# A change to a kernel

A Trainium2 kernel in raw Bass. Each change is traced through the code before it is run; then its result is given, and at the end why.

## The inputs

From the reference program:

~~~python
D_MODEL = 1024
BATCH = 1
SEQ = 128
DEPTH = 2
DEC_BATCH = 1
DEC_SEQ = 512
PAST_LEN = 128
GRID_W = 64
HEAD_DIM = 64
BRANCH_W = 256
N_BRANCH = 4
CHUNK = 128
GMLP_GROUPS = 4
CONV_W = 31
RWKV_HEADS = 4
N_DIR = 2
DECAY_LORA = 64
ICL_LORA = 64
GATE_LORA = 128
ATT_HEADS = 4
KV_HEADS = 2
Q_PER_KV = ATT_HEADS // KV_HEADS
WINDOW = 128
BLOCK = 128
ROPE_BASE = 10000.0
ATT_SCALE = HEAD_DIM ** -0.5
NEG_INF = -1e30
N_GROUPS = 4
EXPERTS_PER_GROUP = 4
N_EXPERTS = N_GROUPS * EXPERTS_PER_GROUP
TOP_K = 2
EXPERT_FF = 256
N_MOD = 6
RMS_EPS = 1e-6
LN_EPS = 1e-5
GN_EPS = 64e-5
SPLIT_SIZES = (BRANCH_W, BRANCH_W, BRANCH_W, BRANCH_W, BRANCH_W, BRANCH_W, BRANCH_W, N_DIR * DECAY_LORA, N_DIR * ICL_LORA, GATE_LORA, ATT_HEADS * HEAD_DIM, KV_HEADS * HEAD_DIM, KV_HEADS * HEAD_DIM)
IN_COLS = sum(SPLIT_SIZES)
kernel_name = 'hybrid_prefix_diffusion_step'
~~~

The reference program's inputs, by name, type and shape:

~~~text
x_prompt: float32 [1, 128, 1024]
x_sample: float32 [1, 512, 1024]
cache_k: float32 [1, 2, 128, 2, 64]
cache_v: float32 [1, 2, 128, 2, 64]
state_rwkv: float32 [1, 2, 2, 4, 64, 64]
c: float32 [1, 1024]
c_ctx: float32 [1024]
norm1_g: float32 [2, 1024]
norm2_g: float32 [2, 1024]
final_norm_g: float32 [1024]
w_mod: float32 [2, 1024, 6144]
b_mod: float32 [2, 6144]
w_in: float32 [2, 1024, 2688]
gmlp_ln_g: float32 [2, 256]
gmlp_ws: float32 [2, 4, 128, 128]
gmlp_bs: float32 [2, 4, 128]
conv_w: float32 [2, 31, 256]
conv_b: float32 [2, 256]
conv_ln_g: float32 [2, 256]
conv_ln_b: float32 [2, 256]
rwkv_w0: float32 [2, 2, 256]
rwkv_w2: float32 [2, 2, 64, 256]
rwkv_a0: float32 [2, 2, 256]
rwkv_a2: float32 [2, 2, 64, 256]
rwkv_g2: float32 [2, 128, 256]
rwkv_kk: float32 [2, 256]
rwkv_ka: float32 [2, 256]
rwkv_rk: float32 [2, 4, 64]
rwkv_lnx_g: float32 [2, 256]
rwkv_lnx_b: float32 [2, 256]
attn_sink: float32 [2, 4]
w_gate: float32 [2, 1024, 4096]
b_gate: float32 [2, 4096]
w_branch: float32 [2, 4, 256, 1024]
w_out: float32 [2, 1024, 1024]
w_rg: float32 [2, 1024, 4]
b_rg: float32 [2, 4]
w_re: float32 [2, 1024, 16]
b_re: float32 [2, 16]
w_e_gate: float32 [2, 16, 1024, 256]
w_e_up: float32 [2, 16, 1024, 256]
w_e_down: float32 [2, 16, 256, 1024]
~~~

## The kernel

This version passes the check below. Parts that the changes do not touch are left out, as marked.

~~~python
from contextlib import ExitStack
import numpy as np
import concourse.bass as bass
from concourse import mybir
F32 = mybir.dt.float32
F32R = mybir.dt.float32r
ALU = mybir.AluOpType
ACT = mybir.ActivationFunctionType
AX = mybir.AxisListType
P = 128
D = 1024
DEPTH = 2
KT = D // P
NB = 5
LAT = NB - 1
TOK = NB * P
W = 256
FT = W // P
HD = 64
# ... lines 20 to 24 left out
OUTS = LINE - 2 * PAD
LAT_OUT = P + PAD
EG = NE // 4
LEVELS = 7
SLOT = KT * 512
# ... lines 30 to 35 left out
SLOTS_MOD, SLOTS_IN, SLOTS_BEHIND, SLOTS_BACK, SLOTS_OUT = 4, 6, 16, KT, 2
AT_IN = SLOTS_MOD
AT_BEHIND = AT_IN + SLOTS_IN
AT_BACK = AT_BEHIND + SLOTS_BEHIND
AT_OUT = AT_BACK + SLOTS_BACK
SLOTS = AT_OUT + SLOTS_OUT
RING = 2
HALF = TOK // 2
PIECES = KT * 4 * 2
STAGES = 4
STEPS = [(0, 0), (1, 4), (2, 3), (3, 2), (4, 1)]
GMLP_PARTS, CONV_PARTS, LN_PARTS, ATT_PARTS, STEP_PARTS = 4, 22, 4, 5, 19
# ... lines 48 to 51 left out
ATT_AT = LN_AT + LN_PARTS
SCAN_AT = ATT_AT + NB * ATT_PARTS
# ... lines 54 to 60 left out
        bank = 6 + n % 2
# ... lines 62 to 74 left out
def closed(n):
    return n + (n < len(PARTS) and PARTS[n][2])
# ... lines 77 to 93 left out
def fields(sizes):
    at, out = 0, {}
    for name, n in sizes:
        out[name] = (at, n)
        at += n
    return out, at
# ... lines 100 to 102 left out
ROWS, NROWS = fields([("gmlp_g", W), ("conv_g", W), ("conv_lb", W), ("w0", 2 * W), ("a0", 2 * W), ("kkw", W), ("ka", W),
                      ("rk", W), ("lnx_g", W), ("lnx_b", W), ("sink", 4), ("br", 20)])
# ... lines 105 to 126 stand in the diff
    "gate_mm": 2 * PIECES, "sig_done": 2 * PIECES, "gates_kept": 16 * PIECES // STAGES,
# ... lines 128 to 131 left out
    **{name: TILES for name in ("tileT_mm", "tile_hi", "tile_split", "gu_half_mm", "gu_mm", "silu_done", "hid_done", "hidT_mm", "hidT_hi", "hidT_split")},
# ... lines 133 to 140 stand in the diff
}
# ... lines 142 to 144 left out
    def value(self, name, k):
        return self.layer * PER[name] + k + (1 if name == "x_done" else 0)
    def next(self, name, n=1):
        self.seen[name] = self.seen.get(name, 0) + n
        return self.value(name, self.seen[name])
# ... lines 150 to 153 left out
def build(nc, a):
    ctx = ExitStack()
    with ctx:
        def sb(name, cols, dt=F32):
            return ctx.enter_context(nc.sbuf_tensor(name, [P, cols], dt))
        def sem(name):
            return ctx.enter_context(nc.semaphore(name))
# ... lines 161 to 164 left out
        brT_mm = sem("brT_mm")
# ... lines 166 to 174 stand in the diff
        dve_chain = sem("dve_chain")
# ... lines 176 to 180 left out
        gb_done = sem("gb_done")
        gelu_done = sem("gelu_done")
        gk_done = sem("gk_done")
        glu_done = sem("glu_done")
        gmlp_mm = sem("gmlp_mm")
        gramB_mm = sem("gramB_mm")
        gramK_mm = sem("gramK_mm")
        hT_act = sem("hT_act")
        hT_dve = sem("hT_dve")
        hT_mm = sem("hT_mm")
        hid_done = sem("hid_done")
        hz_done = sem("hz_done")
# ... lines 193 to 197 left out
        mix_done = sem("mix_done")
# ... lines 199 to 206 stand in the diff
        modc_done = sem("modc_done")
        mrow_done = sem("mrow_done")
        mrow_mm = sem("mrow_mm")
        n_mm = sem("n_mm")
        nl_ready = sem("nl_ready")
        oA_done = sem("oA_done")
        oB_done = sem("oB_done")
# ... lines 214 to 216 left out
        pool_chain = sem("pool_chain")
# ... lines 218 to 221 left out
        qT_done = sem("qT_done")
        qkT_mm = sem("qkT_mm")
        rope_done = sem("rope_done")
# ... lines 225 to 228 left out
        sa_done = sem("sa_done")
        sa_mm = sem("sa_mm")
        scan_ready = sem("scan_ready")
# ... lines 232 to 243 left out
        step_done = sem("step_done")
        step_mm = sem("step_mm")
        t_done = sem("t_done")
        tc_done = sem("tc_done")
# ... lines 248 to 251 left out
        u_done = sem("u_done")
        u_mm = sem("u_mm")
# ... lines 254 to 260 left out
        wout_mm = sem("wout_mm")
# ... lines 262 to 269 stand in the diff
        y_mm = sem("y_mm")
# ... lines 271 to 278 stand in the diff
        tile_stored = [sem(f"tile{i}_stored") for i in range(2)]
# ... lines 280 to 305 left out
        Xt = sb("x", NB * D)
# ... lines 307 to 309 left out
        ring = sb("ring", RING * SLOT)
        arena_at = next_at()
        arena = sb("arena", 20480)
# ... lines 313 to 317 left out
        scanb = sb("scan_masks", NSCANB)
# ... lines 319 to 322 left out
        ps = ctx.enter_context(nc.psum_tensor("ps", [P, 4096], F32))
        x = Xt[:, :].rearrange("p (b d) -> p b d", b=NB)
        h = Ht[:, :].rearrange("p (k t) -> p k t", k=KT)
        def bank(b, n=512):
            return ps[:, b * 512:b * 512 + n]
# ... lines 328 to 336 left out
        ident = fixed("ident")
# ... lines 338 to 349 left out
        w_lo = split("w_lo", ring_at, RING * SLOT)[:, :]
        hz_hi = split("hz_hi", x_at, KT * TOK)[:, :].rearrange("p (k t) -> p k t", k=KT)
        hz_lo = split("hz_lo", arena_at + 4 * 13312, KT * TOK)[:, :].rearrange("p (k t) -> p k t", k=KT)
        wz_hi = [split("wz_hi0", mbc_at, SLOT // 2)[:, :], split("wz_hi1", arena_at + 4 * 18432, SLOT // 2)[:, :]]
        mix_hi = split("mix_hi", h_at, KT * TOK)[:, :].rearrange("p (k t) -> p k t", k=KT)
        mix_lo = split("mix_lo", arena_at + 4 * 8192, KT * TOK)[:, :].rearrange("p (k t) -> p k t", k=KT)
        wo_hi = [split("wo_hi0", rows_at, SLOT // 2)[:, :], split("wo_hi1", arena_at + 4 * 13440, SLOT // 2)[:, :]]
# ... lines 357 to 380 left out
        pT = arena[:, 2048:4096].rearrange("p (s h q) -> p s h q", s=4, h=4)
# ... lines 382 to 394 stand in the diff
        aa = arena[:, 12416:12416 + 512].rearrange("p (d c) -> p d c", d=2)
        kks = arena[:, 12928:12928 + 512].rearrange("p (d c) -> p d c", d=2)
        rt = mbc_t[:, 0:512].rearrange("p (d c) -> p d c", d=2)
# ... lines 398 to 405 stand in the diff
# ... lines 406 to 417 left out
        S = sb("scan_state", 256)[:, :].rearrange("p (g v) -> p g v", g=4)
        S0 = sb("scan_state_scaled", 256)[:, :].rearrange("p (g v) -> p g v", g=4)
# ... lines 420 to 444 left out
        def half_in(ap, v, first=AT_IN):
            at = (first + v // 2) % RING * SLOT + v % 2 * (SLOT // 2)
            return ap[:, at:at + SLOT // 2]
# ... lines 448 to 454 left out
        def over(ap, at, n):
            v = ap.unsqueeze(at)
            return v.broadcast_to([n if i == at else c for i, c in enumerate(v.shape)])
# ... lines 458 to 550 left out
        def _(pool):
            now = Place()
            pool.dma_start(Xt[:, :], a["x"]).then_inc(x_loaded, 16)
            with pool.Fori(0, DEPTH) as layer:
# ... lines 555 to 574 left out
                pool.sem_inc(waits_settled, 1)
# ... lines 576 to 578 left out
                pool.sem_inc(waits_settled, 1)
                nothing = a["stream"][DEPTH * (SLOTS - SLOTS_BACK):].rearrange("s p (r d) -> (s p r) d", d=D)
                for at in range(0, TILES * P, D):
                    n = min(D, TILES * P - at)
# ... lines 583 to 605 stand in the diff
# ... lines 606 to 609 left out
                pool.sem_inc(waits_settled, 1)
                wbranch = a["wbranch"][pick].rearrange("o p c -> (o p) c")
                pool.dma_start(arena[:, 0:1024], wbranch[:, 0:1024]).then_inc(wb0_loaded, 16)
# ... lines 613 to 637 left out
        def _(pe):
            now = Place()
            def mm(out, lhsT, rhs, start=True, stop=True):
                return nc.tensor.matmul(out, lhsT, rhs, start=start, stop=stop)
# ... lines 642 to 710 left out
            with pe.Fori(0, DEPTH) as layer:
# ... lines 712 to 722 left out
                pe.wait_ge(hz_done, now.next("hz_done"))
# ... lines 724 to 730 stand in the diff
                            if g >= 8 and half == 0:
# ... lines 732 to 753 left out
                pe.wait_ge(glu_done, now.next("glu_done"))
# ... lines 755 to 761 stand in the diff
                for b in range(NB):
# ... lines 763 to 769 stand in the diff
                branch_transposes(zab[:, :, 512:768])
                pe.wait_ge(rope_done, now.next("rope_done"))
                pe.wait_ge(brT_done, now.next("brT_done"))
                for g in range(3):
                    for b in range(NB):
                        src = zd[:, 0] if b == 0 else qkr[:, b]
# ... lines 776 to 821 left out
                for s, blocks in enumerate(STEPS):
# ... lines 823 to 843 left out
# ... lines 844 to 913 stand in the diff
                    ins = mm(ps[:, b * W:(b + 1) * W], lorT[:, 2, b * P:(b + 1) * P], col("g2"))
# ... lines 915 to 941 left out
# ... lines 942 to 948 stand in the diff
                            if g == 4 and half == 0:
# ... lines 950 to 1040 left out
        def _(act):
# ... lines 1042 to 1056 left out
            def h_scaled(b_at, rounded=None):
                for f in range(0, KT, 2):
# ... lines 1059 to 1066 left out
                    ins.then_inc(hT_act, 1)
                    act.wait_ge(hT_mm, now.next("hT_mm"))
            def round_in(v):
                j, u = v // 2, AT_IN + v // 2
                if v % 2 == 0:
# ... lines 1072 to 1078 stand in the diff
                    ins = nc.scalar.copy(brT[:, 2 * n + f, :], ps[:, 2048 + 1024 * f:2048 + 1024 * f + TOK])
                ins.then_inc(brT_done, 1)
            def mod_row_out(i, bk):
                act.wait_ge(mod_mm, now.value("mod_mm", i + 1))
                nc.scalar.copy(mod_row, bank(bk)[0:2, :]).then_inc(mod_rows, 1)
# ... lines 1084 to 1088 left out
            def behind_out(lo, hi):
                for what, i, part, bk in PARTS[lo:hi]:
                    if what == "rows" and part:
                        mod_row_out(i, bk)
                    elif what == "cols":
                        mod_column_out(i, bk)
                    elif what == "gate" and part:
                        f, n = i // 8, i % 8 // 2
                        act.wait_ge(gate_mm, now.value("gate_mm", 2 * (i + 1)))
                        if i >= STAGES:
                            act.wait_ge(gates_kept[i % STAGES], now.value("gates_kept", 16 * (i // STAGES)))
                        A(stage[:, i % STAGES], bank(bk, HALF), ACT.Sigmoid,
                          bias=col("bgate")[:, n * KT + f:n * KT + f + 1]).then_inc(sig_done, 2)
# ... lines 1102 to 1107 left out
            with act.Fori(0, DEPTH) as layer:
# ... lines 1109 to 1137 left out
                A(zl[:, :, 0:128], zl[:, :, 0:128], ACT.Tanh).then_inc(lora_done, 1)
# ... lines 1139 to 1145 stand in the diff
                    ins = nc.scalar.copy(cin[f][:, PAD + P + PAD:PAD + P + PAD + LAT * P], ps[:, 1024 * f + P:1024 * f + TOK])
                ins.then_inc(cin_done, 1)
                behind_out(closed(CONV_AT), closed(LN_AT))
                root(rstd)
                act.wait_ge(cln_done, now.next("cln_done"))
                A(zab[:, :, 512:768], zab[:, :, 512:768], ACT.Silu).then_inc(oB_done, 1)
# ... lines 1152 to 1172 left out
                for s, blocks in enumerate(STEPS):
                    part = SCAN_AT + s * STEP_PARTS
# ... lines 1175 to 1182 left out
                    A(at_.rearrange("p d c -> p (d c)"), bank(3), ACT.Exp)
# ... lines 1184 to 1203 stand in the diff
                def mod_rows_out(to):
                    act.wait_ge(mrow_mm, now.next("mrow_mm"))
                    nc.scalar.copy(to[:, 0, :], ps[:, 2048:3072])
                    nc.scalar.copy(to[:, 1, :], ps[:, 3072:4096]).then_inc(mrow_done, 1)
                def round_out(v):
                    u = AT_OUT + v // 2
                    if v % 2 == 0:
# ... lines 1211 to 1217 stand in the diff
                act.wait_ge(proj_mm, now.value("proj_mm", 4 * KT))
# ... lines 1219 to 1226 left out
                for b in range(NB):
                    act.wait_ge(rows_mm, now.next("rows_mm"))
                    at = 1024 + 1024 * (b % 3)
# ... lines 1230 to 1288 left out
        def _(dve):
# ... lines 1290 to 1303 left out
            def h_scaled(b_at, parts=None):
                for f in range(1, KT, 2):
# ... lines 1306 to 1311 left out
                    ins.then_inc(hT_dve, 1)
                    if parts:
                        dve.wait_ge(hT_dve, now.next("hT_dve"))
                        dve.wait_ge(hT_act, now.next("hT_act"))
                        two = slice(f - 1, f + 1)
                        ins = V.tensor_tensor(parts[1][:, two], h[:, two], parts[0][:, two].bitcast(F32), ALU.subtract)
# ... lines 1318 to 1325 stand in the diff
                dve.wait_ge(mod_scale_done, now.next("mod_scale_done"))
            def layer_stats(src):
# ... lines 1328 to 1331 left out
                dve.sem_inc(waits_settled, 1)
# ... lines 1333 to 1337 left out
# ... lines 1338 to 1348 stand in the diff
                V.tensor_reduce(best, vals, AX.X, ALU.max).then_inc(dve_chain, 1)
                dve.wait_ge(dve_chain, now.next("dve_chain"))
                V.tensor_tensor(t20, vals, over(best, 2, n), ALU.is_equal).then_inc(dve_chain, 1)
# ... lines 1352 to 1360 left out
            with dve.Fori(0, DEPTH) as layer:
# ... lines 1362 to 1399 left out
                for t in range(TAPS):
                    for f in range(FT):
                        src = cin[f][:, t:t + OUTS]
# ... lines 1403 to 1406 left out
                    if t < TAPS - 1:
# ... lines 1408 to 1414 stand in the diff
                                          rstd[:, b:b + 1], ALU.subtract, ALU.mult)
# ... lines 1416 to 1418 left out
                V.tensor_tensor(ob, ob, over(row("conv_g"), 1, NB), ALU.mult).then_inc(dve_chain, 1)
                dve.wait_ge(dve_chain, now.next("dve_chain"))
                V.tensor_tensor(ob, ob, over(row("conv_lb"), 1, NB), ALU.add).then_inc(cln_done, 1)
# ... lines 1422 to 1468 left out
                for s, blocks in enumerate(STEPS):
# ... lines 1470 to 1514 left out
                    V.tensor_tensor(kt_, kt_, bt, ALU.mult).then_inc(dve_chain, 1)
                    dve.wait_ge(dve_chain, now.next("dve_chain"))
                    V.tensor_tensor(bt, bt, aa, ALU.mult).then_inc(tilde_done, 1)
                    for d in range(2):
# ... lines 1519 to 1587 stand in the diff
# ... lines 1588 to 1652 left out
                def add_to_x(g):
# ... lines 1654 to 1656 left out
# ... lines 1657 to 1665 stand in the diff
# ... lines 1666 to 1806 left out
def shape_constants():
# ... lines 1808 to 1811 left out
    half = HD // 4
# ... lines 1813 to 1830 left out
    s_, t_ = t[:, None], t[None, :]
# ... lines 1832 to 1834 left out
        up, before = (s_ <= t_, s_ < t_) if d == 0 else (s_ >= t_, s_ > t_)
# ... lines 1836 to 1841 left out
    scanb = np.zeros((P, NSCANB), np.float32)
    for d in range(2):
# ... lines 1844 to 1859 stand in the diff
# ... lines 1860 to 1899 left out
    fix, scanf, scanb = shape_constants()
# ... lines 1901 to 1923 left out
~~~

## The check

Each version is built for the chip and then run in the instruction-level simulator with its race detector on. The run must end, and the outputs must be finite and agree with the reference within bounds. A version can fail by a data race, a semaphore race, a deadlock, NaN or inf, wrong values, a read of memory that it has not written, or a refusal by the build. The simulator fills memory that was never written with NaN and refuses most reads of bytes that still belong to an earlier tile. The race detector takes semaphore waits and drains, with what follows from them, as order. Queue order serves between TensorE's matmuls and transposes, except in the row-tile case below; on another engine it does not order a compute instruction's write after an earlier compute instruction's read, whatever the distance. It also counts as data races, when nothing orders them, two engines on one PSUM bank and 32-partition quadrant, reads included; two matmuls from different row tiles of one tiling mode into one bank and quadrant; and two Pool instructions in which different Q7 cores both read or both write the same 16 partitions, the cores being counted from each operand's start partition. A wait on an engine's compute instruction covers its earlier compute instructions. Most reads of SBUF or PSUM bytes last written under another tensor's name are refused, padding included.

## Change 1, to the kernel above

~~~diff
--- before.py
+++ after.py
@@ -105,22 +105,24 @@
 FIX, NFIX = fields([("ident", P), ("cos", LAT * HD), ("sin", LAT * HD), ("band", 3 * P), ("iota", 4), ("first_row", NE),
                     ("over_row", NE), ("over_tile", OVER), ("one", 1)])
 SCANF, NSCANF = fields([("incl", 2 * P), ("excl", 2 * P), ("halves", 2)])
-SCANB, NSCANB = fields([("gram", 4 * P), ("lev", (LEVELS - 1) * 2 * P), ("lev0", 4 * P)])
+INNER = LEVELS - 2
+SCANB, NSCANB = fields([("gram", 4 * P), ("lev", INNER * 2 * HD), ("lev0", 4 * HD), ("eye", HD)])
+NLS = 3
 PER = {
     **{name: 1 for name in (
         "pads_zeroed", "keys_ready", "scan_ready", "state_ready", "vn_done", "gmlp_mm", "oA_done",
-        "glu_done", "cin_mm", "cin_done", "cln_done", "conv_done", "convT_mm", "oB_done", "rope_done", "qkT_mm", "qT_done",
+        "glu_done", "cin_done", "cln_done", "conv_done", "oB_done", "rope_done", "qkT_mm", "qT_done",
         "lora_done", "lorT_mm", "lorT_done", "g_mm", "oC_done", "gelu_done", "bsig_done",
         "logits_read", "route_max", "route_exp", "chosen_done", "rank_mm", "slots_done", "over_done", "scale_rows_done")},
     "ssq_done": 1 + NB, "mod_scale_done": 2, "mrow_mm": 4, "mrow_done": 3,
-    "pool_chain": 2, "xn_done": 2 * NB, "hT_mm": KT, "hT_act": KT // 2, "hT_dve": KT // 2,
+    "conv_mm": 2, "pool_chain": 1, "xn_done": 2 * NB, "hT_mm": KT, "hT_act": KT // 2, "hT_dve": KT // 2,
     "brT_mm": 4, "brT_done": 4,
     **{name: NB for name in ("scores_mm", "smax_done", "probs_done", "probsT_mm", "probsT_done", "att_mm", "att_done")},
     **{name: len(STEPS) for name in (
         "wa_mm", "wa_pre", "wa_done", "decay_mm", "exp_done", "tilde_done", "s0_done", "tildeT_mm", "tildeT_act", "tildeT_dve",
-        "gramB_mm", "gramK_mm", "gb_done", "gk_done", "n_mm", "u_mm", "u_done", "sa_mm", "sa_done", "step_mm", "step_done")},
-    **{name: len(STEPS) * (LEVELS - 1) for name in ("nl_ready", "x_mm", "xm_done", "y_mm")},
-    "t_done": len(STEPS) * LEVELS, "xf_done": len(STEPS) * (LEVELS - 2), "tc_done": len(STEPS) * (LEVELS - 1),
+        "gramB_mm", "gramK_mm", "gb_done", "gk_done", "n_mm", "nc_done", "t_done", "u_mm", "u_done", "sa_mm", "sa_done", "step_mm", "step_done")},
+    **{name: len(STEPS) * (INNER + 1) for name in ("x_mm", "xm_done", "yt_mm", "tc_done")},
+    **{name: 2 * len(STEPS) * INNER for name in ("nl_ready", "y_mm", "ttc_done")},
     "var_ready": 5 + len(STEPS), "std_ready": 5 + len(STEPS),
     "slot_loaded": 16 * SLOTS // RING,
     **{name: MODS for name in ("mod_mm", "mod_rows", "modT_mm", "modc_done")},
@@ -133,8 +135,8 @@
     **{name: 3 * TILES for name in ("piece_hi", "piece_split")},
     **{name: 2 * TILES for name in ("down_mm", "down_out")},
     "rows_zeroed": 4 * 16, "rows_sent": 2 * NB * 16, "rows_back": 2 * 16, "first_scaled": NB,
-    "mixhi_done": KT, "mixlo_done": KT, "ohi_done": 2 * SLOTS_OUT, "olo_done": 2 * SLOTS_OUT,
-    "hz_done": 1, "zhi_done": 2 * SLOTS_IN, "zlo_done": 2 * SLOTS_IN,
+    "mixhi_done": KT, "mixlo_done": KT,
+    "hz_done": 1, "whi_done": 2 * (SLOTS_IN + SLOTS_OUT), "wlo_done": 2 * (SLOTS_IN + SLOTS_OUT),
     "x_done": NB,
     "params_loaded": 2 * 16, "x_kept": 16, "cache_out": 2 * 16, "state_stored": 16, "x_back": 16, "wb0_loaded": 16, "wb1_loaded": 16,
     "dve_chain": 241,
@@ -166,9 +168,7 @@
         bsig_done = sem("bsig_done")
         cache_out = sem("cache_out")
         cin_done = sem("cin_done")
-        cin_mm = sem("cin_mm")
         cln_done = sem("cln_done")
-        convT_mm = sem("convT_mm")
         conv_done = sem("conv_done")
         decay_mm = sem("decay_mm")
         down_mm = sem("down_mm")
@@ -199,8 +199,6 @@
         modT_mm = sem("modT_mm")
         mixhi_done = sem("mixhi_done")
         mixlo_done = sem("mixlo_done")
-        ohi_done = sem("ohi_done")
-        olo_done = sem("olo_done")
         mod_mm = sem("mod_mm")
         mod_rows = sem("mod_rows")
         mod_scale_done = sem("mod_scale_done")
@@ -262,8 +260,13 @@
         x_back = sem("x_back")
         x_done = sem("x_done")
         x_kept = sem("x_kept")
+        whi_done = sem("whi_done")
+        wlo_done = sem("wlo_done")
+        conv_mm = sem("conv_mm")
         x_mm = sem("x_mm")
-        xf_done = sem("xf_done")
+        yt_mm = sem("yt_mm")
+        ttc_done = sem("ttc_done")
+        nc_done = sem("nc_done")
         xm_done = sem("xm_done")
         xn_done = sem("xn_done")
         xo_done = sem("xo_done")
@@ -271,8 +274,6 @@
         z_act = sem("z_act")
         z_dve = sem("z_dve")
         z_mm = sem("z_mm")
-        zhi_done = sem("zhi_done")
-        zlo_done = sem("zlo_done")
         waits_settled = sem("waits_settled")
         piece_loaded = [sem(f"piece{i}_loaded") for i in range(RAW)]
         tile_loaded = [sem(f"tile{i}_loaded") for i in range(2)]
@@ -382,13 +383,15 @@
         ropet = mbc_t[:, 0:LAT * 384].rearrange("p (b c) -> p b c", b=LAT)
         gb = Xt[:, 0:2048].rearrange("p (g e t) -> p g e t", g=8, e=2)
         gk = Xt[:, 2048:4096].rearrange("p (g e t) -> p g e t", g=8, e=2)
-        nl = Xt[:, 4096:5120].rearrange("p (g t) -> p g t", g=8)
-        Tc = arena[:, 0:512].rearrange("p (g t) -> p g t", g=8)
-        Xc = arena[:, 512:1024].rearrange("p (g t) -> p g t", g=8)
-        TTc = arena[:, 19840:19840 + 512].rearrange("p (g t) -> p g t", g=8)
+        usa = Xt[:, 4096:5120].rearrange("p (e g v) -> p e g v", e=2, g=8)
+        ub, sa = usa[:, 0], usa[:, 1]
+        T2 = arena[:, 0:1024].rearrange("p (e g t) -> p e g t", e=2, g=8)
+        Tc, TTc = T2[:, 0], T2[:, 1]
         TT = arena[:, 1024:2048].rearrange("p (g t) -> p g t", g=8)
-        Xm = arena[:, 2048:3072].rearrange("p (g t) -> p g t", g=8)
-        ar = arena[:, 3072:5120].rearrange("p (g r e t) -> p g r e t", g=4, r=2, e=2)
+        Xc = arena[:, 2048:2560].rearrange("p (g t) -> p g t", g=8)
+        nb = arena[:, 2560:3072].rearrange("p (g t) -> p g t", g=8)
+        ar = arena[:, 3072:4096].rearrange("p (g e t) -> p g e t", g=4, e=2)
+        nl = [arena[:, at:at + 512].rearrange("p (g t) -> p g t", g=8) for at in (4096, 4608, 19840)]
         bT = arena[:, 10880:10880 + 512].rearrange("p (g t) -> p g t", g=4)
         kT = arena[:, 11392:11392 + 512].rearrange("p (g t) -> p g t", g=4)
         sw = arena[:, 11904:11904 + 512].rearrange("p (d c) -> p d c", d=2)
@@ -398,8 +401,6 @@
         at_ = mbc_t[:, 512:1024].rearrange("p (d c) -> p d c", d=2)
         bt = mbc_t[:, 1024:1536].rearrange("p (d c) -> p d c", d=2)
         kt_ = mbc_t[:, 1536:2048].rearrange("p (d c) -> p d c", d=2)
-        ub = nl[:, 0:4, :].rearrange("p a t -> p (a t)").rearrange("p (g v) -> p g v", g=8)
-        sa = nl[:, 4:8, :].rearrange("p a t -> p (a t)").rearrange("p (g v) -> p g v", g=8)
         y = brT[:, 4:6, :].rearrange("p k t -> p (k t)").rearrange("p (b c) -> p b c", b=NB)
         mrow = mbc_t[:, :].rearrange("p (g d) -> p g d", g=2)
         modc = modc_t[:, :].rearrange("p (j g) -> p j g", g=2)
@@ -583,23 +584,17 @@
                     pool.dma_start(rows_dram[at:at + n], nothing[0:n]).then_inc(rows_zeroed, 16)
                 pool.wait_ge(brT_done, now.next("brT_done", 3))
                 pool.sem_inc(waits_settled, 1)
-                nc.gpsimd.memset(Xm, 0.0).then_inc(pool_chain, 1)
-                pool.wait_ge(pool_chain, now.next("pool_chain"))
-                pool.sem_inc(waits_settled, 1)
-                nc.gpsimd.memset(ar[0:64, :, 1], 0.0)
-                nc.gpsimd.memset(ar[64:128, :, 0], 0.0).then_inc(scan_ready, 1)
+                nc.gpsimd.memset(TT, 0.0).then_inc(scan_ready, 1)
                 pool.wait_ge(constants_loaded, 3 * 16)
                 for s, blocks in enumerate(STEPS):
-                    pool.wait_ge(gb_done, now.next("gb_done"))
-                    for lev in range(LEVELS - 1):
-                        if lev:
-                            pool.wait_ge(x_mm, now.next("x_mm"))
-                        for d in range(2):
-                            o = SCANB["lev"][0] + (lev * 2 + d) * P
-                            ins = nc.gpsimd.tensor_tensor(nl[:, 4 * d:4 * d + 4], gb[:, 4 * d:4 * d + 4, 0, :],
-                                                          over(scanb[:, o:o + P], 1, 4), ALU.mult)
-                        ins.then_inc(nl_ready, 1)
-                    pool.wait_ge(x_mm, now.next("x_mm"))
+                    pool.wait_ge(nc_done, now.next("nc_done"))
+                    for lev in range(INNER):
+                        if lev >= NLS:
+                            pool.wait_ge(x_mm, now.value("x_mm", s * (INNER + 1) + lev - NLS + 1))
+                        o = SCANB["lev"][0] + lev * 2 * HD
+                        masks = scanb[:, o:o + 2 * HD].rearrange("p (d t) -> p d t", d=2)
+                        nc.gpsimd.tensor_tensor(nl[lev % NLS].rearrange("p (d h) t -> p d h t", d=2), nb.rearrange("p (d h) t -> p d h t", d=2),
+                                                over(masks, 2, 4), ALU.mult).then_inc(nl_ready, 2)
                     if s == 0:
                         pool.wait_ge(state_ready, now.next("state_ready"))
                         pool.sem_inc(waits_settled, 1)
@@ -724,7 +719,7 @@
                 for j in range(SLOTS_IN):
                     n = 512 if j < SLOTS_IN - 1 else P
                     for half in range(2):
-                        pe.wait_ge(zlo_done, now.next("zlo_done"))
+                        pe.wait_ge(wlo_done, now.next("wlo_done"))
                         w_parts = [t.rearrange("p (k c) -> p k c", k=4)[:, :, 0:n] for t in (wz_hi[half], half_in(w_lo, 2 * j + half))]
                         for b in range(NB):
                             g = j * NB + b
@@ -755,7 +750,7 @@
                 for f in range(FT):
                     for b in range(NB):
                         ins = transpose(ps[:, 1024 * f + b * P:1024 * f + (b + 1) * P], zab[:, b, 512 + f * P:512 + (f + 1) * P])
-                ins.then_inc(cin_mm, 1)
+                ins.then_inc(conv_mm, 1)
                 pe.wait_ge(brT_done, now.next("brT_done"))
                 behind(closed(CONV_AT), closed(LN_AT))
                 pe.wait_ge(conv_done, now.next("conv_done"))
@@ -763,7 +758,7 @@
                     at = 0 if b == 0 else LAT_OUT + (b - 1) * P
                     for f in range(FT):
                         ins = transpose(ps[:, b * W + f * P:b * W + (f + 1) * P], cacc[f][:, at:at + P])
-                ins.then_inc(convT_mm, 1)
+                ins.then_inc(conv_mm, 1)
                 behind(closed(LN_AT), closed(ATT_AT))
                 pe.wait_ge(oB_done, now.next("oB_done"))
                 banks_left(closed(ATT_AT))
@@ -844,70 +839,98 @@
                     behind(closed(part + 5), closed(part + 6))
                     pe.wait_ge(tildeT_act, now.next("tildeT_act"))
                     pe.wait_ge(tildeT_dve, now.next("tildeT_dve"))
+                    pe.sem_inc(waits_settled, 1)
+                    rows64 = (slice(0, 64), slice(64, P))
+                    for g in range(4):
+                        for r in rows64:
+                            for par, of in enumerate(rows64):
+                                mm(bank(4 + par)[r, g * HD:(g + 1) * HD], ar[of, g, 0, r], bT[of, g, r])
+                    for g in range(4):
+                        for r in rows64:
+                            for par, of in enumerate(rows64):
+                                ins = mm(bank(4 + par)[r, (4 + g) * HD:(5 + g) * HD], bT[of, g, r], ar[of, g, 0, r])
+                    ins.then_inc(n_mm, 1)
                     for half, src, made in ((0, bT, gramB_mm), (2048, kT, gramK_mm)):
                         if made is gramK_mm:
                             banks_left(closed(part + 6))
+                            pe.wait_ge(tc_done, now.value("tc_done", s * (INNER + 1) + 1))
+                            pe.wait_ge(nc_done, now.next("nc_done"))
                         for g in range(4):
-                            for par in range(2):
-                                o = half + (2 * g + par) * 256
-                                ins = mm(ps[:, o:o + 256].rearrange("p (e t) -> p e t", e=2), src[:, g], ar[:, g, par])
+                            for par, of in enumerate(rows64):
+                                o = half + par * 1024 + g * 256
+                                ins = mm(ps[:, o:o + 256].rearrange("p (e t) -> p e t", e=2), src[of, g], ar[of, g])
                         ins.then_inc(made, 1)
                     pe.wait_ge(gb_done, now.next("gb_done"))
-                    for g in range(4):
-                        for par in range(2):
-                            o = (2 * g + par) * P
-                            ins = mm(ps[:, o:o + P], ar[:, g, par, 0, :], bT[:, g])
-                    ins.then_inc(n_mm, 1)
                     pe.wait_ge(gk_done, now.next("gk_done"))
                     behind(closed(part + 6), part + 8)
-                    for lev in range(LEVELS - 1):
-                        pe.wait_ge(t_done, now.next("t_done"))
-                        pe.wait_ge(nl_ready, now.next("nl_ready"))
-                        for g in range(8):
-                            ins = mm(bank(0)[:, g * HD:(g + 1) * HD], nl[:, g], Tc[:, g])
+                    for lev in range(INNER + 1):
+                        pe.wait_ge(tc_done, now.next("tc_done"))
+                        if lev < INNER:
+                            pe.wait_ge(nl_ready, now.next("nl_ready", 2))
+                            pe.sem_inc(waits_settled, 1)
+                            for g in range(8):
+                                for r in rows64:
+                                    ins = mm(bank(0)[r, g * HD:(g + 1) * HD], nl[lev % NLS][r, g], Tc[r, g])
+                        else:
+                            pe.sem_inc(waits_settled, 1)
+                            for g in (0, 4, 1, 5, 2, 6, 3, 7):
+                                early, late = rows64 if g < 4 else rows64[::-1]
+                                ins = mm(bank(0)[late, g * HD:(g + 1) * HD], gb[early, g, 0, late], Tc[early, g])
                         ins.then_inc(x_mm, 1)
                         lo, mid, hi = level_parts(part, lev)
                         behind(lo, mid)
                         pe.wait_ge(xm_done, now.next("xm_done"))
-                        if lev < LEVELS - 2:
+                        if lev:
+                            pe.wait_ge(ttc_done, now.next("ttc_done", 2))
+                        pe.sem_inc(waits_settled, 1)
+                        if lev < INNER:
                             for g in range(8):
-                                mm(bank(2)[:, g * HD:(g + 1) * HD], TT[:, g], Xc[:, g])
-                            pe.wait_ge(xf_done, now.next("xf_done"))
-                            pe.wait_ge(tc_done, now.next("tc_done"))
+                                for r in rows64:
+                                    ins = mm(bank(2)[r, g * HD:(g + 1) * HD], TTc[r, g], Xc[r, g])
+                            ins.then_inc(y_mm, 2)
                             for g in range(8):
-                                ins = mm(bank(3)[:, g * HD:(g + 1) * HD], Xm[:, g], TTc[:, g])
+                                for r in rows64:
+                                    ins = mm(bank(3)[r, g * HD:(g + 1) * HD], Xc[r, g], TTc[r, g])
                         else:
-                            pe.wait_ge(tc_done, now.next("tc_done"))
-                            pe.sem_inc(waits_settled, 1)
-                            for g in range(8):
-                                early, late = (slice(0, 64), slice(64, P)) if g < 4 else (slice(64, P), slice(0, 64))
+                            for g in (0, 4, 1, 5, 2, 6, 3, 7):
+                                early, late = rows64 if g < 4 else rows64[::-1]
                                 ins = mm(bank(3)[early, g * HD:(g + 1) * HD], Xc[late, g], TTc[late, g])
-                        ins.then_inc(y_mm, 1)
+                        ins.then_inc(yt_mm, 1)
                         behind(mid, hi)
                     pe.wait_ge(t_done, now.next("t_done"))
                     pe.wait_ge(s0_done, now.next("s0_done"))
                     def v_of(g8):
                         hd = g8 % 4
                         return zc[:, blocks[g8 // 4], 512 + hd * HD:512 + (hd + 1) * HD]
+                    def by_row_half(at, g):
+                        return bank(at + g % 2)[:, g // 2 * HD:(g // 2 + 1) * HD]
                     for g in range(8):
-                        mm(bank(2)[:, g * HD:(g + 1) * HD], ar[:, g // 2, g % 2, 0, :], S0[:, g // 2], True, False)
-                        ins = mm(bank(2)[:, g * HD:(g + 1) * HD], gk[:, g, 0, :], v_of(g), False, True)
+                        of = rows64[g % 2]
+                        mm(by_row_half(2, g), ar[of, g // 2, 0, :], S0[of, g // 2], g < 2, False)
+                    for g in range(8):
+                        ins = mm(by_row_half(2, g), gk[:, g, 0, :], v_of(g), False, g >= 6)
                     ins.then_inc(u_mm, 1)
+                    for g in range(8):
+                        of = rows64[g % 2]
+                        mm(by_row_half(0, g), ar[of, g // 2, 1, :], S0[of, g // 2], g < 2, False)
+                    for g in range(8):
+                        mm(by_row_half(0, g), gk[:, g, 1, :], v_of(g), False, False)
                     pe.wait_ge(u_done, now.next("u_done"))
                     for g in range(8):
-                        ins = mm(bank(3)[:, g * HD:(g + 1) * HD], TT[:, g], ub[:, g])
+                        ins = mm(bank(2)[:, g * HD:(g + 1) * HD], TT[:, g], ub[:, g])
                     ins.then_inc(sa_mm, 1)
                     pe.wait_ge(sa_done, now.next("sa_done"))
                     for g in range(8):
-                        o = bank(0)[:, g * HD:(g + 1) * HD]
-                        mm(o, ar[:, g // 2, g % 2, 1, :], S0[:, g // 2], True, False)
-                        mm(o, gb[:, g, 1, :], sa[:, g], False, False)
-                        mm(o, gk[:, g, 1, :], v_of(g), False, True)
-                    for g in range(8):
-                        d, par, hd = g // 4, g % 2, g % 4
-                        o = ps[par * 64:(par + 1) * 64, 512 + (g // 2) * HD:512 + (g // 2 + 1) * HD]
-                        mm(o, bt[:, d, hd * HD:(hd + 1) * HD], sa[:, g], True, False)
-                        ins = mm(o, kt_[:, d, hd * HD:(hd + 1) * HD], v_of(g), False, True)
+                        mm(by_row_half(0, g), gb[:, g, 1, :], sa[:, g], False, g >= 6)
+                    for g in range(0, 8, 2):
+                        for way in range(2):
+                            for par in range(2):
+                                d, hd = g // 4, g % 4 + par
+                                o = bank(3)[rows64[par], g // 2 * HD:(g // 2 + 1) * HD]
+                                if way == 0:
+                                    mm(o, bt[:, d, hd * HD:(hd + 1) * HD], sa[:, g + par], True, False)
+                                else:
+                                    ins = mm(o, kt_[:, d, hd * HD:(hd + 1) * HD], v_of(g + par), False, True)
                     ins.then_inc(step_mm, 1)
                 pe.wait_ge(step_done, now.next("step_done", len(STEPS)))
                 for b in range(NB):
@@ -942,7 +965,7 @@
                 pe.wait_ge(mixlo_done, now.next("mixlo_done", KT))
                 for c in range(SLOTS_OUT):
                     for half in range(2):
-                        pe.wait_ge(olo_done, now.next("olo_done"))
+                        pe.wait_ge(wlo_done, now.next("wlo_done"))
                         w_parts = [t.rearrange("p (k c) -> p k c", k=4) for t in (wo_hi[half], half_in(w_lo, 2 * c + half, AT_OUT))]
                         for b in range(NB):
                             g = c * NB + b
@@ -1072,7 +1095,7 @@
                     act.wait_ge(slot_loaded[u % RING], now.load(u))
                 if v >= 2:
                     act.wait_ge(z_mm, now.value("z_mm", 2 * ((j - 1) * NB + (NB if v % 2 else 1))))
-                nc.scalar.copy(wz_hi[v % 2], half_in(ring, v)).then_inc(zhi_done, 1)
+                nc.scalar.copy(wz_hi[v % 2], half_in(ring, v)).then_inc(whi_done, 1)
             def branch_out(n):
                 act.wait_ge(brT_mm, now.next("brT_mm"))
                 for f in range(FT):
@@ -1139,7 +1162,7 @@
                 root(rstd)
                 behind_out(0, closed(CONV_AT))
                 branch_out(0)
-                act.wait_ge(cin_mm, now.next("cin_mm"))
+                act.wait_ge(conv_mm, now.next("conv_mm"))
                 act.wait_ge(pads_zeroed, now.next("pads_zeroed"))
                 for f in range(FT):
                     nc.scalar.copy(cin[f][:, PAD:PAD + P], ps[:, 1024 * f:1024 * f + P])
@@ -1184,20 +1207,23 @@
                     A(gm.rearrange("p g e -> p (g e)"), bank(4, 8), ACT.Exp).then_inc(exp_done, 1)
                     behind_out(part + WA_PARTS, closed(part + 5))
                     act.wait_ge(tildeT_mm, now.next("tildeT_mm"))
-                    for par in range(2):
-                        r = slice(64 * par, 64 * par + 64)
-                        nc.scalar.copy(ar[r, :, par, 0, :], bank(0)[r].rearrange("p (g t) -> p g t", g=4))
+                    nc.scalar.copy(ar[:, :, 0, :], bank(0).rearrange("p (g t) -> p g t", g=4))
                     nc.scalar.copy(bT, bank(2).rearrange("p (g t) -> p g t", g=4)).then_inc(tildeT_act, 1)
-                    behind_out(closed(part + 5), part + 8)
+                    behind_out(closed(part + 5), closed(part + 6))
+                    act.wait_ge(n_mm, now.next("n_mm"))
+                    nc.scalar.copy(nb.rearrange("p (g r) t -> p r g t", r=2),
+                                   ps[:, 2048:3072].rearrange("p (r e g t) -> p r e g t", r=2, e=2, g=4)[:, :, 1]).then_inc(nc_done, 1)
+                    behind_out(closed(part + 6), part + 8)
                     for lev in range(LEVELS - 1):
                         act.wait_ge(x_mm, now.next("x_mm"))
                         nc.scalar.copy(Xc.rearrange("p g t -> p (g t)"), bank(0)).then_inc(xm_done, 1)
                         lo, _, hi = level_parts(part, lev)
                         behind_out(lo, hi)
                     act.wait_ge(u_mm, now.next("u_mm"))
-                    nc.scalar.copy(ub.rearrange("p g v -> p (g v)"), bank(2)).then_inc(u_done, 1)
+                    nc.scalar.copy(ub.rearrange("p (g r) v -> p r g v", r=2),
+                                   ps[:, 1024:2048].rearrange("p (r g v) -> p r g v", r=2, g=8)[:, :, 0:4]).then_inc(u_done, 1)
                     act.wait_ge(sa_mm, now.next("sa_mm"))
-                    nc.scalar.mul(sa.rearrange("p g v -> p (g v)"), bank(3), -1.0).then_inc(sa_done, 1)
+                    nc.scalar.mul(sa.rearrange("p g v -> p (g v)"), bank(2), -1.0).then_inc(sa_done, 1)
                 root(gs2)
                 behind_out(closed(NORM_AT), len(PARTS))
                 branch_out(2)
@@ -1211,7 +1237,7 @@
                         act.wait_ge(slot_loaded[u % RING], now.load(u))
                     if v >= 2:
                         act.wait_ge(wout_mm, now.value("wout_mm", 1 if v == 2 else NB))
-                    nc.scalar.copy(wo_hi[v % 2], half_in(ring, v, AT_OUT)).then_inc(ohi_done, 1)
+                    nc.scalar.copy(wo_hi[v % 2], half_in(ring, v, AT_OUT)).then_inc(whi_done, 1)
                 for f in range(KT):
                     act.wait_ge(mix_done, now.value("mix_done", 4 * (f + 1)))
                     nc.scalar.copy(mix_hi[:, f], mixT[:, f]).then_inc(mixhi_done, 1)
@@ -1318,8 +1344,8 @@
                 if parts:
                     ins.then_inc(hz_done, 1)
             def rest_in(v):
-                dve.wait_ge(zhi_done, now.next("zhi_done"))
-                V.tensor_tensor(half_in(w_lo, v), half_in(ring, v), wz_hi[v % 2].bitcast(F32), ALU.subtract).then_inc(zlo_done, 1)
+                dve.wait_ge(whi_done, now.next("whi_done"))
+                V.tensor_tensor(half_in(w_lo, v), half_in(ring, v), wz_hi[v % 2].bitcast(F32), ALU.subtract).then_inc(wlo_done, 1)
             def mod_scale(s_at, norm):
                 V.scalar_tensor_tensor(A1, modc[:, s_at:s_at + KT, :], 1.0, over(col(norm), 2, 2),
                                                               ALU.add, ALU.mult).then_inc(mod_scale_done, 1)
@@ -1338,11 +1364,12 @@
                 V.tensor_scalar(rstd, var, LN_EPS, None, ALU.add).then_inc(var_ready, 1)
                 inverse_root(rstd)
             def masked_gram(dst, half):
-                for d in range(2):
-                    o = SCANB["gram"][0] + 2 * d * P
-                    ins = V.tensor_tensor(dst[:, 4 * d:4 * d + 4].rearrange("p g e t -> p g (e t)"),
-                                          ps[:, half + 1024 * d:half + 1024 * d + 1024].rearrange("p (g c) -> p g c", g=4),
-                                          over(scanb[:, o:o + 2 * P], 1, 4), ALU.mult)
+                o = SCANB["gram"][0]
+                masks = scanb[:, o:o + 4 * P].rearrange("p (d c) -> p d c", d=2)
+                for r in range(2):
+                    ins = V.tensor_tensor(dst.rearrange("p (d g r) e t -> p d g r (e t)", d=2, r=2)[:, :, :, r],
+                                          ps[:, half + 1024 * r:half + 1024 * r + 1024].rearrange("p (d g c) -> p d g c", d=2, g=2),
+                                          over(masks, 2, 2), ALU.mult)
                 return ins
             def first_max(vals, n, best, onehot):
                 iota = over(fixed("iota")[:, 0:n], 1, NB)
@@ -1408,7 +1435,7 @@
                         ins.then_inc(dve_chain, 1)
                         dve.wait_ge(dve_chain, now.next("dve_chain"))
                 ins.then_inc(conv_done, 1)
-                dve.wait_ge(convT_mm, now.next("convT_mm"))
+                dve.wait_ge(conv_mm, now.value("conv_mm", 2))
                 layer_stats(lambda b: ps[:, b * W:(b + 1) * W])
                 for b in range(NB):
                     ins = V.tensor_scalar(zab[:, b, 512:768], ps[:, b * W:(b + 1) * W], mv[:, 2 * b:2 * b + 1],
@@ -1519,69 +1546,54 @@
                         ins = V.tensor_tensor(S0[:, 2 * d:2 * d + 2], S[:, 2 * d:2 * d + 2], over(gm[:, 2 * d:2 * d + 2, d], 2, HD), ALU.mult)
                     ins.then_inc(s0_done, 1)
                     dve.wait_ge(tildeT_mm, now.next("tildeT_mm"))
-                    for par in range(2):
-                        r = slice(64 * par, 64 * par + 64)
-                        V.tensor_copy(ar[r, :, par, 1, :], bank(1)[r].rearrange("p (g t) -> p g t", g=4))
+                    V.tensor_copy(ar[:, :, 1, :], bank(1).rearrange("p (g t) -> p g t", g=4))
                     V.tensor_copy(kT, bank(3).rearrange("p (g t) -> p g t", g=4)).then_inc(tildeT_dve, 1)
+                    dve.wait_ge(nc_done, now.next("nc_done"))
+                    o, n = SCANB["lev0"]
+                    T16 = T2.rearrange("p e g t -> p (e g) t")
+                    for r in range(2):
+                        ins = V.tensor_tensor(T16.rearrange("p (d g r) t -> p d g r t", d=4, r=2)[:, :, :, r],
+                                              bank(4 + r).rearrange("p (d g t) -> p d g t", d=4, g=2),
+                                              over(scanb[:, o:o + n].rearrange("p (d t) -> p d t", d=4), 2, 2), ALU.mult)
+                    ins.then_inc(dve_chain, 1)
+                    dve.wait_ge(dve_chain, now.next("dve_chain"))
+                    o, n = SCANB["eye"]
+                    V.tensor_tensor(T16, T16, over(scanb[:, o:o + n], 1, 16), ALU.add).then_inc(tc_done, 1)
                     dve.wait_ge(gramB_mm, now.next("gramB_mm"))
                     masked_gram(gb, 0).then_inc(gb_done, 1)
                     dve.wait_ge(gramK_mm, now.next("gramK_mm"))
                     masked_gram(gk, 2048).then_inc(gk_done, 1)
-                    dve.wait_ge(gb_done, now.next("gb_done"))
-                    lv = SCANB["lev0"][0]
+                    dve.wait_ge(tc_done, now.value("tc_done", s * (INNER + 1) + 1))
+                    blocks64 = (slice(0, 64), slice(64, P))
+                    by_problem = [bank(i).rearrange("p (g t) -> p g t", g=8) for i in range(4)]
+                    for lev in range(INNER):
+                        dve.wait_ge(y_mm, now.next("y_mm", 2))
+                        V.tensor_tensor(Tc, Tc, by_problem[2], ALU.subtract).then_inc(tc_done, 1)
+                        dve.wait_ge(yt_mm, now.next("yt_mm"))
+                        V.tensor_tensor(TTc, TTc, by_problem[3], ALU.subtract).then_inc(ttc_done, 2)
+                        dve.wait_ge(tc_done, now.value("tc_done", s * (INNER + 1) + lev + 2))
+                        dve.wait_ge(ttc_done, now.next("ttc_done", 2))
+                    for r in blocks64:
+                        V.tensor_copy(TT[r, :, r], TTc[r])
+                    dve.wait_ge(yt_mm, now.next("yt_mm"))
                     for d in range(2):
-                        V.tensor_tensor(TT[:, 4 * d:4 * d + 4], gb[:, 4 * d:4 * d + 4, 0, :],
-                                        over(scanb[:, lv + (2 + d) * P:lv + (3 + d) * P], 1, 4), ALU.mult)
-                    dve.wait_ge(n_mm, now.next("n_mm"))
-                    blocks64 = (slice(0, 64), slice(64, P))
-                    for r in blocks64:
-                        for d in range(2):
-                            ins = V.tensor_tensor(Tc[r, 4 * d:4 * d + 4], bank(d)[r].rearrange("p (g t) -> p g t", g=4)[:, :, r],
-                                                  over(scanb[r, lv + d * P + r.start:lv + d * P + r.stop], 1, 4), ALU.mult)
-                    ins.then_inc(dve_chain, 1)
-                    dve.wait_ge(dve_chain, now.next("dve_chain"))
-                    V.tensor_tensor(TT, TT, over(ident, 1, 8), ALU.add)
-                    for r in blocks64:
-                        ins = V.tensor_tensor(Tc[r], Tc[r], over(ident[r, r], 1, 8), ALU.add)
+                        early, late = blocks64 if d == 0 else blocks64[::-1]
+                        ins = V.tensor_scalar(TT[early, 4 * d:4 * d + 4, late], by_problem[3][early, 4 * d:4 * d + 4],
+                                              -1.0, None, ALU.mult)
                     ins.then_inc(t_done, 1)
-                    dve.wait_ge(t_done, now.next("t_done"))
-                    for r in blocks64:
-                        ins = V.tensor_copy(TTc[r], TT[r, :, r])
-                    ins.then_inc(tc_done, 1)
-                    for lev in range(LEVELS - 1):
-                        by_problem = [bank(i).rearrange("p (g t) -> p g t", g=8) for i in range(4)]
-                        if lev < LEVELS - 2:
-                            dve.wait_ge(xm_done, now.value("xm_done", s * (LEVELS - 1) + lev + 1))
-                            for r in blocks64:
-                                ins = V.tensor_copy(Xm[r, :, r], Xc[r])
-                            ins.then_inc(xf_done, 1)
-                        dve.wait_ge(y_mm, now.next("y_mm"))
-                        dve.wait_ge(tc_done, now.next("tc_done"))
-                        if lev < LEVELS - 2:
-                            V.tensor_tensor(Tc, Tc, by_problem[2], ALU.subtract)
-                            for r in blocks64:
-                                ins = V.tensor_tensor(TT[r, :, r], TT[r, :, r], by_problem[3][r], ALU.subtract)
-                            ins.then_inc(t_done, 1)
-                            V.tensor_tensor(TTc, TTc, by_problem[3], ALU.subtract).then_inc(tc_done, 1)
-                        else:
-                            for d in range(2):
-                                early, late = blocks64 if d == 0 else blocks64[::-1]
-                                ins = V.tensor_scalar(TT[early, 4 * d:4 * d + 4, late], by_problem[3][early, 4 * d:4 * d + 4],
-                                                      -1.0, None, ALU.mult)
-                            ins.then_inc(t_done, 1)
-                        dve.wait_ge(t_done, now.next("t_done"))
                     dve.wait_ge(step_mm, now.next("step_mm"))
                     for d, blk in enumerate(blocks):
                         first = (s < 3) and not (s == 0 and d == 1)
                         if s == 0 and d == 1:
                             ins.then_inc(dve_chain, 1)
                             dve.wait_ge(dve_chain, now.next("dve_chain"))
-                        src = bank(0)[:, d * W:(d + 1) * W]
+                        src = ps[:, 0:1024].rearrange("p (r d g c) -> p d g r c", r=2, d=4, g=2)[:, d]
+                        to = y[:, blk].rearrange("p (g r c) -> p g r c", g=2, r=2)
                         if first:
-                            ins = V.tensor_copy(y[:, blk], src)
+                            ins = V.tensor_copy(to, src)
                         else:
-                            ins = V.tensor_tensor(y[:, blk], y[:, blk], src, ALU.add)
-                    V.tensor_tensor(S0, S0, bank(1, 256).rearrange("p (g v) -> p g v", g=4), ALU.add).then_inc(dve_chain, 1)
+                            ins = V.tensor_tensor(to, to, src, ALU.add)
+                    V.tensor_tensor(S0, S0, bank(3, 256).rearrange("p (g v) -> p g v", g=4), ALU.add).then_inc(dve_chain, 1)
                     dve.wait_ge(dve_chain, now.next("dve_chain"))
                     dst = state_out if s == 0 else S
                     for d in range(2):
@@ -1657,9 +1669,9 @@
                     dve.wait_ge(dve_chain, now.next("dve_chain"))
                     return V.tensor_tensor(xv, xv, acc, ALU.add)
                 def rest_out(v):
-                    dve.wait_ge(ohi_done, now.next("ohi_done"))
+                    dve.wait_ge(whi_done, now.next("whi_done"))
                     V.tensor_tensor(half_in(w_lo, v, AT_OUT), half_in(ring, v, AT_OUT), wo_hi[v % 2].bitcast(F32),
-                                    ALU.subtract).then_inc(olo_done, 1)
+                                    ALU.subtract).then_inc(wlo_done, 1)
                 dve.wait_ge(modc_done, now.next("modc_done", MODS - SLOTS_MOD))
                 mod_scale(4 * KT, "norm2")
                 rest_out(0)
@@ -1844,16 +1856,19 @@
         strict, incl = (s_ < t_, s_ <= t_) if d == 0 else (s_ > t_, s_ >= t_)
         o = SCANB["gram"][0] + 2 * d * P
         scanb[:, o:o + P], scanb[:, o + P:o + 2 * P] = strict, incl
-        for lev in range(LEVELS):
+        for lev in range(LEVELS - 1):
             m = 1 << lev
-            pair = (s_ // (2 * m) == t_ // (2 * m)) & (s_ // m != t_ // m) & strict
+            pair = ((s_ // (2 * m) == t_ // (2 * m)) & (s_ // m != t_ // m) & strict).astype(np.float32)
+            blocks = lambda v: np.concatenate([v[:64, :64], v[64:, 64:]])
             if lev:
-                o = SCANB["lev"][0] + ((lev - 1) * 2 + d) * P
-                scanb[:, o:o + P] = pair
+                o = SCANB["lev"][0] + ((lev - 1) * 2 + d) * HD
+                scanb[:, o:o + HD] = blocks(pair)
             else:
-                o = SCANB["lev0"][0] + d * P
-                scanb[:, o:o + P] = -pair.T.astype(np.float32)
-                scanb[:, o + 2 * P:o + 3 * P] = -pair.astype(np.float32)
+                o = SCANB["lev0"][0] + d * HD
+                scanb[:, o:o + HD] = -blocks(pair.T)
+                scanb[:, o + 2 * HD:o + 3 * HD] = -blocks(pair)
+    o = SCANB["eye"][0]
+    scanb[:, o:o + HD] = np.concatenate([np.eye(HD)] * 2)
     return fix, scanf, scanb
 def kernel(**inputs):
     import concourse.bacc as bacc
~~~

### Trace

1. Hunks in order.
- Constants: `INNER` = 5, `NLS` = 3. `lev` is 5·2·64 columns, `lev0` 4·64, `eye` 64. `PER` is rewritten for `conv_mm`, `whi_done`, `wlo_done`, `x_mm`, `xm_done`, `yt_mm`, `tc_done`, `nl_ready`, `y_mm`, `ttc_done`, `nc_done`, `t_done`, `pool_chain`.
- Semaphores: declarations follow.
- Buffers: `usa` in Xt; `T2`, `TT`, `Xc`, `nb`, `ar` and three `nl` in arena.
- Pool: memset of `TT`; level masks over `nb` into the `nl` ring.
- PE: `wlo_done`, `conv_mm`, `n_mm` in banks 4/5, grams split by row half, 64-row levels, u/y/state in banks 0 to 3.
- ACT: whole `ar` copy, `nb` copy, `ub`/`sa`.
- DVE: `masked_gram`, T16, levels, y from banks 0/1, state from bank 3.
- Host masks.

2. Arena layout. T2 0:1024, TT 1024:2048, Xc 2048:2560, nb 2560:3072, ar 3072:4096 (4·2·128), nl 4096:4608, 4608:5120, 19840:20352. None overlap, and the arena has 20480 columns. `usa` is 2·8·64 = 1024 in Xt 4096:5120, behind gk at 2048:4096. Clean.

3. Merged semaphores. ACT adds 12 in-rounds and 4 out-rounds to `whi_done`: 16 = 2·(6+2). DVE takes them with `next` in the same order, and so does PE with `wlo_done`. `conv_mm` gets 2 per layer. ACT waits for 1 and DVE for 2. The second increment follows `conv_done`, which DVE gives only after the ACT-made input, so no wait is met by the wrong increment.

4. Per-step counts. `tc_done`: one after the eye add plus five in the loop = 6. PE takes six `next`, and its gramK wait is s·6+1. `yt_mm`: 5+1 from PE, 5+1 waits on DVE. `y_mm` and `ttc_done`: 5·2; PE waits `ttc_done` at levels 1 to 5. `nl_ready`: 5·2, taken at levels 0 to 4. `x_mm`: 6; ACT loops `LEVELS - 1` = 6. `t_done`: 1 and 1. `dve_chain`: one removed from the T set-up, one added, so 241 still holds. `pool_chain` loses exactly the removed use.

5. Could the `nl` ring be overwritten early? Level 3 writes nl[0] after `x_mm` s·6+1, the end of level 0's read. Level 4 writes nl[1] after s·6+2. The next step's level 0 is behind `nc_done`, which ACT gives after consuming all six `x_mm`. `nb` is rewritten after the next `n_mm`, and PE had waited for all ten `nl_ready` increments. Ordered both ways.

6. Deadlock in the new order? PE issues `n_mm`, then gramB. ACT empties behind-parts up to `closed(part + 6)`, which PE issued before `n_mm`, then makes `nc_done`. DVE waits `nc_done`, gives `tc_done` 1, then waits `gramB_mm`. PE's gramK wait needs only those. No cycle.

7. Bank conflicts around `n_mm`. Bank 4 takes only row half 0, bank 5 only row half 64. ACT reads the e=1 halves of both, and DVE starts on them only after `nc_done`. gramK overwrites banks 4/5 after `tc_done`, and 6/7 after `banks_left`. gramB puts par 0 in banks 0/1 and par 1 in 2/3, after both tilde copies. Within each of these products, no row half shares a bank with the other.

8. Row tiles in the levels. `bank(0)[r, ...]` comes from row half r, so the quadrants are disjoint. At level 5, [64:128] comes from row half 0 for g<4, and [0:64] from row half 64 for g≥4. The previous writers there were the opposite halves, but `xm_done` of level 4 stands between. Bank 3 at level 5 is likewise behind `ttc_done`. `pe.sem_inc(waits_settled, 1)` stands after the waits, so both row halves follow them. Closed.

9. gramK and u have no such settle. If the last wait held only the first matmul, would par 1 be loose? At gramK the last wait is `nc_done`, already implied by the preceding `tc_done`. At u the last is `s0_done`, which comes before `t_done` on DVE, and `t_done` is waited first. Both are covered either way.

10. Hazards on T and X. DVE changes Tc after `y_mm`, and the following transposed matmuls read Xc and TTc only. TTc changes after `yt_mm`. DVE waits on its own `tc_done` and `ttc_done` before the next in-place subtract and before the `TT` copies. ACT writes the next Xc only after a later `x_mm`, behind the earlier `yt_mm` on PE.

11. Algebra. `n_mm` gives first [t,s], then [s,t], for head 2g+par. The view (e d)(g)(r) of T16 meets bank 4+r as (e d)(g)(t), and masks [-pairᵀ d0, d1, -pair d0, d1] match. `nb` takes e=1, matching the gb-style mask. TTcᵀXc equals the old block-diagonal product. Level 5 reads `gb[early, g, 0, late]`, and every such entry belongs to the m=64 pair. The rest of bank 0 is old finite data that the last product skips. Host masks fill levels 0 to 5.

12. TT zeros. The memset covers all 1024 columns once a layer. DVE writes only the diagonal blocks and [early, late], so the other corner stays zero. The next step's overwrite follows `step_mm`. The `scan_ready` waiter is in lines left out. The old memsets of `ar` and Xm needed one before PE used them, and DVE's TT writes follow PE's products.

13. Written-bits. u: start at g<2 clears banks 2 and 3 once; later 64-column groups find clear bits and overwrite, then the gk pass adds. The Trainium skill's PSUM page allows this idiom, first_mm only on the first matmul of the bank. Banks 0/1 work alike; the intervening `sa_mm` starts clear bank 2 only. State in bank 3: each start is followed by its add before the next g starts, on disjoint quadrants per par. Full-height matmuls after a 64-row one are another tiling mode, so queue order serves.

14. Read-out. `ub` takes columns 0:256 of banks 2 and 3; bank 3 is rewritten after `u_done`. The y source (r)(d g) c maps to (g r c) correctly. Each DVE instruction has one PSUM input.

15. DVE now reads state from bank 3 after `step_mm`. Would the next step's `wa_mm` hit bank 3 first? Its bank is in lines left out. The printed `bank(3)` Exp follows `decay_mm`, whose waits are also left out. No printed line shows a clash.

16. `wb0` lands on arena 0:1024 after a wait in left-out lines. The old Xc there was read by PE after the last `x_mm`, so that wait already had to reach past the removed one.

17. No fault follows from the printed lines. The riskiest new access is the bank 3 reuse, where `pe.wait_ge(u_done, ...)`, `pe.wait_ge(t_done, ...)` and `pe.wait_ge(ttc_done, ...)` close the printed part. The forecast is a pass, with the unseen `wa_mm` bank as the remaining doubt.

Verdict before the run: it passes the check (chance of passing: 79 in 100).

### Result

The version passed the check. It also gave the right result on a Trainium2 chip.

## Why change 1 passed

A near version failed with a data race:

~~~text
PsumBankConflict: PSUM bank conflict (core 0): Activation READ(ps) and the earlier DVE READ(ps) both use PSUM bank 4, partitions 0-31, and nothing orders them: the earlier instruction is DVE instruction #249 and engine Activation is only synchronized with DVE instructions through #248.
Prior Instruction I-11232 : DVE TensorTensor wait:S[n_mm]>=R[DVE_tmp_11004] out=[dt.float32@arena_set:[[20480, 128], [128, 8], [1, 64]]] in=[dt.float32@ps_set+2048:[[4096, 128], [1, 512]], dt.float32@scan_masks_set+1152:[[1472, 128], [64, 4], [0, 2], [1, 64]]] op=AluOpType.mult 
[cut]
~~~

From that version to this one:

~~~diff
--- before.py
+++ after.py
@@ -840,4 +840,5 @@
                     pe.wait_ge(tildeT_act, now.next("tildeT_act"))
                     pe.wait_ge(tildeT_dve, now.next("tildeT_dve"))
+                    pe.sem_inc(waits_settled, 1)
                     rows64 = (slice(0, 64), slice(64, P))
                     for g in range(4):
@@ -867,8 +868,10 @@
                         if lev < INNER:
                             pe.wait_ge(nl_ready, now.next("nl_ready", 2))
+                            pe.sem_inc(waits_settled, 1)
                             for g in range(8):
                                 for r in rows64:
                                     ins = mm(bank(0)[r, g * HD:(g + 1) * HD], nl[lev % NLS][r, g], Tc[r, g])
                         else:
+                            pe.sem_inc(waits_settled, 1)
                             for g in (0, 4, 1, 5, 2, 6, 3, 7):
                                 early, late = rows64 if g < 4 else rows64[::-1]
@@ -880,4 +883,5 @@
                         if lev:
                             pe.wait_ge(ttc_done, now.next("ttc_done", 2))
+                        pe.sem_inc(waits_settled, 1)
                         if lev < INNER:
                             for g in range(8):
@@ -1545,5 +1549,5 @@
                     V.tensor_copy(ar[:, :, 1, :], bank(1).rearrange("p (g t) -> p g t", g=4))
                     V.tensor_copy(kT, bank(3).rearrange("p (g t) -> p g t", g=4)).then_inc(tildeT_dve, 1)
-                    dve.wait_ge(n_mm, now.next("n_mm"))
+                    dve.wait_ge(nc_done, now.next("nc_done"))
                     o, n = SCANB["lev0"]
                     T16 = T2.rearrange("p e g t -> p (e g) t")
~~~

The easiest place to break is the read-out of `n_mm`. Its matmuls fill banks 4 and 5, and two engines then read both banks. ACT copies the second half of each into `nb` and gives `nc_done`. DVE multiplies all 512 columns of `bank(4 + r)` into `T16`.

In the near version both engines waited only for `n_mm`, so nothing ordered the two reads. The message names that pair: DVE instruction #249, a TensorTensor with `wait:S[n_mm]` reading `ps_set+2048` (bank 4, r = 0), against an Activation READ. The Activation is likely the `nb` copy, whose instruction is cut from the message.

This version has `dve.wait_ge(nc_done, now.next("nc_done"))`. The increment sits on ACT's copy, so DVE starts only once that copy is complete. PE then waits for `tc_done` and `nc_done` before gramK rewrites the two banks.

The deciding rule is that two engines on one PSUM bank and quadrant need an order, even when both only read. The check and the message state it. The Trainium skill's PSUM page agrees and reports ScalarE-read with VectorE-read collisions on trn2. The near version on a chip: not run.

The trace in hindsight. Step 7 decided it: "DVE starts on them only after `nc_done`" is the very order that the near version lacked. The recount agrees: 16 for `whi_done`; per scan step, 6 for `tc_done`, `yt_mm` and `x_mm`, and 10 each for `nl_ready`, `y_mm` and `ttc_done`. Steps 12, 15 and 16 rested partly on left-out lines: the `scan_ready` waiter, the bank of `wa_mm`, and the wait before the `wb0_loaded` load. The pass settles these for the simulator, as it reported no clash there, and the chip run gave the right result.

To carry over. When a change makes a second engine read a PSUM bank that another engine also reads after the same matmul, check that one reader waits for the other's completion and not only for the matmul.
